# A change to a kernel

A Trainium2 kernel in raw Bass. Each change is traced through the code before it is run; then its result is given, and at the end why.

## The inputs

From the reference program:

~~~python
D_MODEL = 1024
BATCH = 1
SEQ = 256
DEPTH = 2
A_HEADS = 8
A_HEAD_DIM = 64
A_ROT_DIM = A_HEAD_DIM // 4
A_WIDTH = A_HEADS * A_HEAD_DIM
MOBA_BLOCK = 256
MOBA_TOPK = 3
MOBA_Q_CHUNK = 16
B_HEADS = 8
B_NOPE_DIM = 64
B_ROPE_DIM = 32
B_QK_DIM = B_NOPE_DIM + B_ROPE_DIM
B_V_DIM = 64
B_WIDTH = B_HEADS * B_V_DIM
B_Q_RANK = 384
B_KV_RANK = 256
ATTN_Q_BLOCK = 128
ROPE_THETA = 500000.0
N_BRANCH = 2
EPS = 1e-6
NEG = -1e30
D_FF = 2816
N_EXPERTS = 8
EXPERT_TOPK = 2
N_DENSE = (DEPTH + 1) // 2
N_MOE = DEPTH // 2
IN_SPLITS = (A_WIDTH, A_WIDTH, A_WIDTH, B_Q_RANK, B_KV_RANK, B_ROPE_DIM, N_BRANCH * D_MODEL)
IN_WIDTH = sum(IN_SPLITS)
SPLIT_IDX = tuple(int(v) for v in np.cumsum(IN_SPLITS)[:-1])
kernel_name = "hybrid_moba_mla_gated_moe_block"
_drawn_inputs = setup_inputs
def setup_inputs(seed: int = 0) -> dict:
    key = jax.random.key(seed)
    ks = jax.random.split(key, 24)
    f32 = jnp.float32
    def w(k, shape, fan_in):
        return jax.random.normal(k, shape, f32) * (fan_in ** -0.5)
    def g(k, shape):
        return 1.0 + 0.1 * jax.random.normal(k, shape, f32)
    return {
        "x": jax.random.normal(ks[0], (BATCH, SEQ, D_MODEL), f32),
        "attn_norm": g(ks[1], (DEPTH, D_MODEL)),
        "w_in": w(ks[2], (DEPTH, D_MODEL, IN_WIDTH), D_MODEL),
        "moba_q_norm": g(ks[3], (DEPTH, A_HEAD_DIM)),
        "moba_k_norm": g(ks[4], (DEPTH, A_HEAD_DIM)),
        "mla_cq_norm": g(ks[5], (DEPTH, B_Q_RANK)),
        "w_uq": w(ks[6], (DEPTH, B_Q_RANK, B_HEADS * B_QK_DIM), B_Q_RANK),
        "mla_ckv_norm": g(ks[7], (DEPTH, B_KV_RANK)),
        "w_ukv": w(ks[8], (DEPTH, B_KV_RANK, B_HEADS * (B_NOPE_DIM + B_V_DIM)), B_KV_RANK),
        "mla_q_norm": g(ks[9], (DEPTH, B_QK_DIM)),
        "mla_k_norm": g(ks[10], (DEPTH, B_QK_DIM)),
        "w_branch_a": w(ks[11], (DEPTH, A_WIDTH, D_MODEL), A_WIDTH),
        "w_branch_b": w(ks[12], (DEPTH, B_WIDTH, D_MODEL), B_WIDTH),
        "w_out": w(ks[13], (DEPTH, D_MODEL, D_MODEL), D_MODEL),
        "ffn_norm": g(ks[14], (DEPTH, D_MODEL)),
        "dense_w_gate_up": w(ks[15], (N_DENSE, D_MODEL, 2 * D_FF), D_MODEL),
        "dense_w_down": w(ks[16], (N_DENSE, D_FF, D_MODEL), D_FF),
        "router_w": w(ks[17], (N_MOE, D_MODEL, N_EXPERTS), D_MODEL),
        "expert_w_gate_up": w(ks[18], (N_MOE, N_EXPERTS, D_MODEL, 2 * D_FF), D_MODEL),
        "expert_w_down": w(ks[19], (N_MOE, N_EXPERTS, D_FF, D_MODEL), D_FF),
    }
def setup_inputs(seed=0):
    import zlib
    import numpy as np
    out = dict(_drawn_inputs(seed))
    spreads = {}
    factors = {}
    for name, (base, spread) in spreads.items():
        noise = np.random.default_rng([zlib.crc32(name.encode()), seed]).standard_normal(out[name].shape)
        drawn = base * np.exp(spread * noise) if base else spread * noise
        out[name] = __import__('jax').numpy.asarray(drawn.astype(out[name].dtype))
    for name, factor in factors.items():
        out[name] = (out[name] * factor).astype(out[name].dtype)
    return out
~~~

## The kernel

This version passes the check below. Parts that the changes do not touch are left out, as marked.

~~~python
import math
from contextlib import ExitStack
import numpy as np
import concourse.bass as bass
from concourse import mybir
F32 = mybir.dt.float32
F32R = mybir.dt.float32r
I32 = mybir.dt.int32
ALU = mybir.AluOpType
ACT = mybir.ActivationFunctionType
AX_X = mybir.AxisListType.X
P = 128
D = 1024
T = 256
NT = T // P
DT = D // P
DEPTH = 2
# ... lines 18 to 21 left out
A_DIM, A_ROT = 64, 16
B_NOPE, B_ROT, B_V = 64, 32, 64
# ... lines 24 to 33 left out
NEXP, TOPK = 8, 2
CAP = 128
PASSES = -(-T // CAP)
ITEMS = NEXP * PASSES
SLOTS = 4
SLOT = 3 * GROUP * DT
EXP_W = (512, 512, 512, 512, 384, 384)
EXP_AT = (0, 512, 1024, 1536, 2048, 2432)
EXP_G = len(EXP_W)
# ... lines 43 to 46 left out
PER_ITEM = 6 * EXP_G
# ... lines 48 to 53 left out
def unit_no(i, p):
    if isinstance(i, int) and i == 0:
        return p if p < 4 else p - 2
    return i * PER_ITEM + (p - 2)
# ... lines 58 to 61 left out
def unit_size(p):
    if p in (4, 5) or p % 6 > 3:
        lo, hi = pieces(EXP_G - 1 if p in (4, 5) else (p - 10) // 6)[p % 2]
        return (hi - lo) * D
    return 4 * EXP_W[p // 6]
def loads_of(i, p):
    if isinstance(i, int) and i == 0:
        return 16 * (unit_no(0, p) // E_RING + 1)
    return i * (16 * PER_ITEM // E_RING) + 16 * ((p - 2) // E_RING + 1)
CONST = {}
# ... lines 72 to 78 stand in the diff
def constants():
    c = np.zeros((P, NCONST), np.float32)
    def put(name, a):
        c[:, CONST[name][0]:CONST[name][1]] = a
# ... lines 83 to 89 left out
    for name, rot in (("a", A_ROT), ("b", B_ROT)):
        inv = (THETA ** (-np.arange(0, rot, 2, dtype=np.float64) / rot)).astype(np.float32)
        ang = (np.arange(T, dtype=np.float32)[:, None] * inv[None, :]).astype(np.float64)
        cos, sin = np.cos(ang), np.sin(ang)
        both = lambda a, b: np.concatenate([a, b], 1).reshape(NT, P, rot).transpose(1, 0, 2).reshape(P, NT * rot)
        put(f"cos_{name}", both(cos, cos))
# ... lines 96 to 101 stand in the diff
        self.bank, self.fill, self.free, self.done = bank, fill, free, done
    def at(self, i, fills, drains):
        return Tile(self.bank, i * fills + self.fill, i * drains + self.free, i * drains + self.done)
# ... lines 105 to 107 left out
    def use(self, bank, evacs=1, fills=1):
# ... lines 109 to 115 left out
class Slots:
    def __init__(self, n):
        self.frees, self.loads = [0] * n, [0] * n
        self.last = [None] * n
    def use(self, slot, dmas, tile_key=None):
        before = self.last[slot]
        self.loads[slot] += 16 * dmas
        if tile_key is None:
            self.frees[slot] += 1
            self.last[slot] = self.frees[slot]
# ... lines 126 to 132 stand in the diff
    MIX_LAST = {"low": ("ckv", 1), "q": ("q", 1), "k": ("k", 1), "v": ("v", 1), "up": ("ukv", 1, 1),
                "g0": ("gate", 1), "g1": ("gate", 3), "g2": ("gate", 5), "g3": ("gate", 7),
                "bra": ("br", DT - 1), "brb": ("br", DT - 1), "wo0": None, "wo1": ("wo", 1, 1)}
# ... lines 136 to 138 left out
            tile["hT", n, dp] = banks.turns(8, 2)
# ... lines 140 to 190 left out
        slots.last[DENSE_SLOTS[s]] = "dense"
# ... lines 192 to 198 left out
        for half in range(2):
            tile["dense", t, half] = banks.use(4 + 2 * t + half, 1, 0)
    plan_mixer(1)
    tile["route"] = banks.use(0)
# ... lines 203 to 211 left out
    with ExitStack() as ctx:
        def sb(name, shape, dt=F32):
            return ctx.enter_context(nc.sbuf_tensor(name, shape, dt))
        def sem(name):
            return ctx.enter_context(nc.semaphore(name))
        ps = [ctx.enter_context(nc.psum_tensor(f"ps{b}", [P, 512], F32)) for b in range(8)]
        x = sb("x_res", [P, NT, D])
        h = sb("h_scaled", [P, NT, D])
        MIX_COLS = 20224
        def placed(name, shape):
            addr = -(-nc.sbuf_base // 32) * 32
            return addr, sb(name, shape)
        ring0_at, ring0 = placed("ring0", [P, SLOT])
# ... lines 225 to 237 stand in the diff
        ss_x, rs_x = small[:, 0:2], small[:, 2:4]
        ss_low, rs_low = small[:, 4:8], small[:, 8:12]
# ... lines 240 to 245 left out
        top = [0]
        def part(n):
            top[0] += n
            return top[0] - n
# ... lines 250 to 275 left out
        top[0] = 0
        o_sg = o = part(NT * GROUP)
        sg = mix[:, o:o + NT * GROUP].rearrange("p (t c) -> p t c", t=NT)
        o_hff = o = part(NT * GROUP)
# ... lines 280 to 296 stand in the diff
            at[0] += 4 * math.prod(shape[1:])
            return t_
        hT_parts = [sr(f"hT_{p_}", [P, DT, T]) for p_ in ("hi", "lo")]
        w_hi, w_lo = ([sr(f"w_{p_}{q}", [P, UNIT]) for q in range(6)] for p_ in ("hi", "lo"))
        hffT_at = at[0]
# ... lines 302 to 309 stand in the diff
        assert exp_at + 8 * E_UNIT * E_SPLIT <= hffT_at
        def unit_at(r):
            return ring[1 + r // 3][:, (r % 3) * E_UNIT:(r % 3 + 1) * E_UNIT]
        eT = [nc.alloc_sbuf_tensor_at(f"eT_{p_}", [P, DT, CAP], F32R, offset=ring0_at + 4 * DT * CAP * n)
              for n, p_ in enumerate(("hi", "lo"))]
        g_row = ring[0][:, 2 * DT * CAP:2 * DT * CAP + D]
# ... lines 316 to 323 stand in the diff
        drained = [sem(f"bank{b}_drained") for b in range(8)]
        x_in = sem("x_in")
# ... lines 326 to 328 left out
        gcol_set = sem("gcol_set")
# ... lines 330 to 332 left out
        h_scaled = sem("h_scaled")
# ... lines 334 to 364 left out
        e_turned_hi = sem("e_turned_hi")
        e_turned = sem("e_turned")
# ... lines 367 to 378 stand in the diff
        route_in = sem("route_in")
        route_exp = sem("route_exp")
        sel_bits = sem("sel_bits")
        route_ready = sem("route_ready")
        items_known = sem("items_known")
        sel_ready = sem("sel_ready")
        staged = sem("staged")
        dve_step = sem("dve_step")
        out_done = sem("out_done")
# ... lines 388 to 391 left out
        def w_view(slot, kts, cols, at=0):
# ... lines 393 to 396 left out
        GL = 2 * DT + 5
# ... lines 398 to 403 left out
        def _(sp):
            def rows(ap):
                return ap.rearrange("(k p) c -> p k c", p=P)
            def until_free(slot, before):
                if isinstance(before, int):
                    sp.wait_ge(freed[slot], before)
                elif before == "dense":
                    sp.wait_ge(split_ready, UNITS)
                elif before is not None:
                    sp.wait_ge(filled[tile[before].bank], tile[before].fill)
            def load_mixer(l, names):
                w_in = a["w_in"][l]
                for name in names:
# ... lines 417 to 432 left out
                    for dst, src in parts:
                        sp.dma_start(dst, src).then_inc(loaded[slot], 16)
            def load_gate_up(slot, gate_up, j):
                dst = ring[slot][:, 0:2 * GU].rearrange("p (k s c) -> p k s c", k=DT, s=2)
                for n in range(2):
                    sp.dma_start(dst[:, :, n, :], rows(gate_up[:, bass.ds(j * GROUP + n * DFF, GROUP)])).then_inc(
                        loaded[slot], 16)
            def load_down(slot, down, j):
                sp.dma_start(w_view(slot, GROUP // P, D, 2 * GU), rows(down[bass.ds(j * GROUP, GROUP), :])).then_inc(
                    loaded_down[slot], 16)
            sp.dma_start(x[:, :, :], a["x"][0].rearrange("(t p) c -> p t c", p=P)).then_inc(x_in, 16)
            load_mixer(0, MIX[:1])
            sp.wait_ge(gain_in, 16 * GAIN_ROW_DMAS)
            sp.wait_ge(const_in, 16)
            sp.wait_ge(route_in, 16 * 5)
# ... lines 448 to 455 left out
            def split(n):
                sp.wait_ge(split_ready, n)
# ... lines 458 to 469 left out
            def load_up(i, p, e, j, piece, first):
# ... lines 471 to 474 left out
                sp.dma_start(dst, rows(src)).then_inc(unit_in[r], 16)
            def load_dn(r, e, j, piece):
                lo, hi = pieces(j)[piece]
                dst = unit_at(r)[:, 0:(hi - lo) * D].rearrange("p (k c) -> p k c", k=hi - lo)
                src = a["expert_w_down"][0, e][EXP_AT[j] + lo * P:EXP_AT[j] + hi * P, :]
                sp.dma_start(dst, rows(src)).then_inc(unit_in[r], 16)
            def ring_free(i, p):
# ... lines 482 to 486 left out
                if isinstance(n, int) and n == E_RING:
                    until_free(0, exp_before[0])
                    sp.dma_start(g_row, a["ffn_norm"][DEPTH - 1].partition_broadcast(P)).then_inc(g_row_in, 16)
                sp.wait_ge(e_split, n + (1 - E_RING))
# ... lines 491 to 507 left out
            sp.wait_ge(items_known, 1)
            last = sp.value_load(last_item[0:1, 0:1], min_val=NEXP - 1, max_val=ITEMS - 1)
            with sp.If(last > NEXP - 1):
                for k in range(1, PASSES):
                    load_item(k * NEXP, 0, NEXP - 1)
                    with sp.Fori(1, NEXP) as e:
                        load_item(e + k * NEXP, e, e - 1)
# ... lines 515 to 525 stand in the diff
                pe.wait_ge(drained[t.bank], t.free)
            def start(t):
# ... lines 528 to 536 left out
                    t_ = tile["hT", n, dp]
# ... lines 538 to 545 left out
                    evacuated(tile["hT", n, dp])
# ... lines 547 to 551 left out
            def mixer(l):
# ... lines 553 to 604 left out
                def q_k(k):
                    if k < HEADS:
                        lo = (k % 2) * A_DIM
# ... lines 608 to 789 left out
                t_ = tile["route"]
# ... lines 791 to 812 left out
            def gate_up_e(i, j, first):
                w = EXP_W[j]
                if not (first and j == 0):
                    pe.wait_ge(hid_done, i * EXP_G + j)
                for piece in range(4):
                    p = up_at(j) + piece
                    pe.wait_ge(e_split, unit_no(i, p) + 1)
                    q = split_of(p, first)
                    for kk in range(4):
                        kt = 4 * (piece % 2) + kk
                        last = three_e(ps[piece // 2][:, 0:w], [part_[:, kt, :] for part_ in eT], q,
                                       slice(kk * w, (kk + 1) * w), kt == 0, kt == DT - 1)
                    last.then_inc(e_used, 1)
# ... lines 826 to 832 stand in the diff
                    for b in range(lo, hi):
                        for half in range(2):
                            at = (b - lo) * D + half * 512
                            last = three_e(ps[4 + half][:, :], [part_[:, b, :] for part_ in e_hidT], split_of(p, first),
                                           slice(at, at + 512), j + b == 0, False)
                    last.then_inc(e_used, 1)
            def down_last(i):
                pe.wait_ge(e_turned, i * EXP_G)
                for piece, (lo, hi) in enumerate(pieces(EXP_G - 1)):
                    p = dn_pos(EXP_G - 1) + piece
                    pe.wait_ge(e_split, unit_no(i, p) + 1)
# ... lines 844 to 849 left out
            def turn_e(i, j, first):
                pe.wait_ge(hid_done, i * EXP_G + (j + 1))
                if not (first and j == 0):
                    pe.wait_ge(e_turned, i * EXP_G + j)
# ... lines 854 to 902 stand in the diff
                for half in range(2):
                    for piece, (lo, hi) in enumerate(pieces(EXP_G - 1)):
                        for b in range(lo, hi):
                            at = (b - lo) * D + half * 512
# ... lines 907 to 928 stand in the diff
            pe.wait_ge(items_known, 1)
            last = pe.value_load(last_item[0:1, 0:1], min_val=NEXP - 1, max_val=ITEMS - 1)
            with pe.If(last > NEXP - 1):
# ... lines 932 to 935 left out
        def _(act):
            def full(t_):
                act.wait_ge(filled[t_.bank], t_.fill)
            act.dma_start(cst[:, :], a["consts"]).then_inc(const_in, 16)
            for name, w, n in (("attn", "attn_norm", DT), ("ffn", "ffn_norm", DT), ("cq", "mla_cq_norm", 3),
                               ("ckv", "mla_ckv_norm", 2)):
                r = DEPTH * G0[name]
                act.dma_start(gcol_rows[r:r + DEPTH * n, :], a[w].rearrange("l (r c) -> (l r) c", c=P)).then_inc(gain_in, 16)
# ... lines 944 to 948 left out
            def copy_out(dst, t_, src):
                act.copy(dst, src).then_inc(drained[t_.bank], 1)
# ... lines 951 to 954 left out
                    t_ = tile["hT", n, dp]
# ... lines 956 to 964 left out
            def copy_high_e(i, p, first=False):
# ... lines 966 to 970 left out
                act.copy(e_hi[q][:, 0:m], unit_at(r)[:, 0:m]).then_inc(e_hi_ready, 1)
            def mixer(l):
# ... lines 973 to 995 left out
                for j, rs in enumerate(((0, 1), (2,), (3, 4))):
                    t_ = tile["lowT", l, j]
                    full(t_)
                    for n, r in enumerate(rs):
                        g = gain(l, "cq", r) if r < 3 else gain(l, "ckv", r - 3)
                        act.mul(lowT[:, r, :], ps[t_.bank][:, n * T:(n + 1) * T], g).then_inc(drained[t_.bank], 1)
# ... lines 1002 to 1069 left out
                for j in range(4):
                    part_ = both[:, :, j * 2 * T:(j + 1) * 2 * T]
                    act.activation(part_, part_, ACT.Sigmoid).then_inc(gate_ready, 1)
                if l == DEPTH - 1:
                    act.wait_ge(merged_ready, DT * DEPTH)
# ... lines 1075 to 1092 left out
            def copy_high(q, slot, before, load):
# ... lines 1094 to 1097 left out
                act.copy(w_hi[q][:, :], ring[slot][:, q * UNIT:(q + 1) * UNIT]).then_inc(hi_ready, 1)
            def silu(tiles, used):
                act.wait_ge(unit_used, used)
                for t, t_ in enumerate(tiles):
                    act.activation(sg[:, t, :], ps[t_.bank][:, 0:GROUP], ACT.Silu).then_inc(silu_done, 1)
            def turned_high(t_, tiles):
                full(t_)
                act.copy(hffT[0][:, :, 0:tiles * P], view(t_.bank, 2, T)[:, :, 0:tiles * P]).then_inc(turned_hi, 1)
# ... lines 1106 to 1137 left out
            act.wait_ge(gcol_set, 2)
            mixer(0)
            dense()
            for t in range(NT):
                for half in range(2):
# ... lines 1143 to 1148 stand in the diff
                for g in range(2):
                    act.wait_ge(gath_done, i * 2 + (g + 1))
                    act.copy(eT[0][:, 4 * g:4 * g + 4, :], view(6 + g, 4, CAP)).then_inc(gath_hi, 1)
            def silu_e(i, j, first):
                act.wait_ge(e_used, unit_no(i, up_at(j) + 1) + 1)
                if not (first and j == 0):
                    act.wait_ge(hid_done, i * EXP_G + j)
                act.activation(e_act[:, 0:EXP_W[j]], ps[0][:, 0:EXP_W[j]], ACT.Silu).then_inc(e_silu, 1)
# ... lines 1157 to 1166 stand in the diff
                turns = {(9 if first and j == 0 else up_at(j) + 9): j for j in range(EXP_G - 1)}
                for p in order:
# ... lines 1169 to 1172 left out
                    if p == 0:
                        if not first:
                            act.wait_ge(e_used, i * PER_ITEM - 4)
                        gathered(i)
# ... lines 1177 to 1190 stand in the diff
                    act.wait_ge(unit_in[r], i * (16 * PER_ITEM // E_RING) + 16 * PER_ITEM // E_RING)
# ... lines 1192 to 1198 stand in the diff
            act.wait_ge(items_known, 1)
            last = act.value_load(last_item[0:1, 0:1], min_val=NEXP - 1, max_val=ITEMS - 1)
# ... lines 1201 to 1205 left out
        def _(dve):
            steps = [0]
            def step(ins):
                steps[0] += 1
                ins.then_inc(dve_step, 1)
                dve.wait_ge(dve_step, steps[0])
            def full(t_):
                dve.wait_ge(filled[t_.bank], t_.fill)
            def norm(n, l, gain_name, parts=False):
                dve.wait_ge(norm_rstd, n + 1)
                for t in range(NT):
                    dve.tensor_scalar(h[:, t, :], x[:, t, :], rs_x[:, t:t + 1], None, ALU.mult).then_inc(h_scaled, 1)
                if parts:
                    for dp in range(DT // 2):
                        t_ = tile["hT", n, dp]
                        dve.wait_ge(gathered_hi, 2 * dp + 2)
                        for j in range(2):
                            m = 2 * dp + j
                            dve.scalar_tensor_tensor(
                                out=hT_parts[1][:, m, :], in0=view(t_.bank, 2, T)[:, j, :], scalar=gain(l, gain_name, m),
                                in1=hT_parts[0][:, m, :].bitcast(F32), op0=ALU.mult, op1=ALU.subtract).then_inc(
                                drained[t_.bank], 1)
                    return
                for dp in range(0, DT // 2, 2):
                    t_ = tile["hT", n, dp]
                    full(t_)
                    for j in range(2):
                        dve.tensor_scalar(hT[:, 2 * dp + j, :], view(t_.bank, 2, T)[:, j, :],
                                          gain(l, gain_name, 2 * dp + j), None, ALU.mult).then_inc(drained[t_.bank], 1)
            def head_pieces(l, w):
# ... lines 1236 to 1238 left out
                lo = B_NOPE if branch_b else 0
# ... lines 1240 to 1265 left out
            def mixer(l):
                norm(2 * l, l, "attn")
                dve.wait_ge(low_rstd, l + 1)
                for t in range(NT):
                    for j, (lo, hi) in enumerate(((0, Q_RANK), (Q_RANK, Q_RANK + KV_RANK))):
                        t_ = tile[("cq", "ckv")[j], l, t]
                        dve.wait_ge(drained[t_.bank], t_.done)
                        dve.tensor_scalar(low[:, t, lo:hi], low[:, t, lo:hi], rs_low[:, 2 * t + j:2 * t + j + 1], None,
                                          ALU.mult).then_inc(low_scaled, 1)
# ... lines 1275 to 1292 left out
                def softmax_max(k):
# ... lines 1294 to 1298 left out
                    ins = dve.scalar_tensor_tensor(out=sc[:, k % 2, :], in0=ps[t_.bank][:, 0:3 * P], scalar=scale,
# ... lines 1300 to 1323 left out
                for m in range(DT):
# ... lines 1325 to 1329 left out
                    ins = dve.tensor_tensor(pair, view(t_.bank, 2, T), gates, ALU.mult)
                    ins.then_inc(drained[t_.bank], 1)
                    dve.wait_ge(drained[t_.bank], t_.done)
                    dve.tensor_tensor(merged[:, m, :], pair[:, 0, :], pair[:, 1, :], ALU.add).then_inc(merged_ready, 1)
# ... lines 1334 to 1340 left out
            def low_of_unit(no, r, q, m):
                dve.wait_ge(e_hi_ready, no)
                dve.tensor_tensor(e_lo[q][:, 0:m], unit_at(r)[:, 0:m], e_hi[q][:, 0:m].bitcast(F32),
                                  ALU.subtract).then_inc(e_split, 1)
            def split_low_e(i, p, first=False):
                low_of_unit(unit_no(i, p) + 1, ring_of(p, first), split_of(p, first), unit_size(p))
            def add_to_x(*key):
                for t in range(NT):
                    for half in range(2):
# ... lines 1350 to 1352 left out
                        xs = x[:, t, half * 512:(half + 1) * 512]
                        dve.tensor_tensor(xs, xs, ps[t_.bank][:, :], ALU.add).then_inc(drained[t_.bank], 1)
            def split_low(q, slot, n, at):
                dve.wait_ge(hi_ready, n + (at + 1))
                dve.tensor_tensor(w_lo[q][:, :], ring[slot][:, q * UNIT:(q + 1) * UNIT], w_hi[q][:, :].bitcast(F32),
                                  ALU.subtract).then_inc(split_ready, 1)
            def hidden(tiles, n_silu):
                for t, t_ in enumerate(tiles):
                    dve.wait_ge(silu_done, n_silu + t)
                    dve.tensor_tensor(hff[:, t, :], sg[:, t, :], ps[t_.bank][:, GROUP:2 * GROUP], ALU.mult).then_inc(
                        drained[t_.bank], 1)
            def turned_low(t_, n_turned, tiles):
                dve.wait_ge(turned_hi, n_turned)
                cols = slice(0, tiles * P)
                dve.tensor_tensor(hffT[1][:, :, cols], view(t_.bank, 2, T)[:, :, cols], hffT[0][:, :, cols].bitcast(F32),
                                  ALU.subtract).then_inc(drained[t_.bank], 1)
# ... lines 1369 to 1397 left out
            dve.wait_ge(gcol_set, 1)
            dve.tensor_copy(gcol[:, :], ps[7][:, 0:2 * GL]).then_inc(gcol_set, 1)
            dve.wait_ge(gcol_set, 2)
            mixer(0)
            dense()
# ... lines 1403 to 1414 stand in the diff
            other = lg.unsqueeze(2).broadcast_to([P, NT, NEXP, NEXP])
            own = lg.unsqueeze(3).broadcast_to([P, NT, NEXP, NEXP])
# ... lines 1417 to 1424 left out
            dve.tensor_tensor(less, lg, r2[0].unsqueeze(2).broadcast_to([P, NT, NEXP]), ALU.subtract).then_inc(route_ready, 1)
# ... lines 1426 to 1437 left out
            step(dve.tensor_scalar(r2[5][:, 0:1], r2[4][:, 0:1], float(NEXP - 1), None, ALU.add))
            dve.tensor_copy(last_item[0:1, 0:1], r2[5][0:1, 0:1]).then_inc(items_known, 1)
# ... lines 1440 to 1461 stand in the diff
                    cols = slice(4 * g, 4 * g + 4)
                    dve.tensor_tensor(eT[1][:, cols, :], view(6 + g, 4, CAP), eT[0][:, cols, :].bitcast(F32),
                                      ALU.subtract).then_inc(gath_lo, 1)
            def hidden_e(i, j, used):
                dve.wait_ge(e_silu, i * EXP_G + (j + 1))
                dve.wait_ge(e_used, used)
                w = EXP_W[j]
                dve.tensor_tensor(e_hid[:, 0:w], e_act[:, 0:w], ps[1][:, 0:w], ALU.mult).then_inc(hid_done, 1)
            def turned_low_e(no, blocks):
# ... lines 1471 to 1486 stand in the diff
                        continue
                    if not (first and p < E_SPLIT):
# ... lines 1489 to 1493 left out
                    if p == 3 and not first:
                        turned_low_e(i * EXP_G, BLOCKS[-1])
# ... lines 1496 to 1530 stand in the diff
            last = dve.value_load(last_item[0:1, 0:1], min_val=NEXP - 1, max_val=ITEMS - 1)
            with dve.If(last > NEXP - 1):
# ... lines 1533 to 1536 left out
        def _(pool):
# ... lines 1538 to 1549 left out
            for l in range(DEPTH):
# ... lines 1551 to 1554 left out
                for w in range(4):
# ... lines 1556 to 1563 left out
                        last.then_inc(kr_placed, 1)
                    pool.wait_ge(sq_used, 4 * l + w + 1)
# ... lines 1566 to 1578 stand in the diff
    nc = _bacc.Bacc("TRN2", target_bir_lowering=False, num_devices=1)
    arrays = {n: np.ascontiguousarray(inputs[n]) for n in _INS}
# ... lines 1581 to 1584 left out
~~~

## The check

Each version is built for the chip and then run in the instruction-level simulator with its race detector on. The run must end, and the outputs must be finite and agree with the reference within bounds. A version can fail by a data race, a semaphore race, a deadlock, NaN or inf, wrong values, a read of memory that it has not written, or a refusal by the build. The simulator fills memory that was never written with NaN and refuses most reads of bytes that still belong to an earlier tile.

## Change 1, to the kernel above

~~~diff
--- before.py
+++ after.py
@@ -72,7 +72,7 @@
 _at = 0
 for _name, _n in (("ident", P), ("mask", 3 * P), ("earlier", P), ("ones", P), ("slot_no", CAP),
                   ("cos_a", NT * A_ROT), ("sin_a", NT * A_ROT), ("cos_b", NT * B_ROT),
-                  ("sin_b", NT * B_ROT), ("lower8", NEXP * NEXP)):
+                  ("sin_b", NT * B_ROT), ("lower8", NEXP * NEXP), ("token", NT), ("spare", 1)):
     CONST[_name] = (_at, _at + _n)
     _at += _n
 NCONST = _at
@@ -96,6 +96,8 @@
         put(f"sin_{name}", both(-sin, sin))
     e = np.arange(NEXP)
     put("lower8", (e[None, :] < e[:, None]).reshape(1, -1))
+    put("token", 1.0 + i[:, None] + P * np.arange(NT)[None, :])
+    put("spare", 1.0 + T + i[:, None])
     return c
 class Tile:
     def __init__(self, bank, fill, free, done):
@@ -126,7 +128,7 @@
         else:
             self.last[slot] = tile_key
         return slot, before, self.loads[slot]
-def trunk(nc, a, out):
+def trunk(nc, a, out, h_rows, acc):
     banks, slots = Banks(8), Slots(SLOTS)
     MIX = ["low", "q", "k", "v", "up", "g0", "g1", "g2", "g3", "bra", "brb", "wo0", "wo1"]
     MIX_DMAS = {"up": 2}
@@ -225,13 +227,13 @@
         ring = [ring0] + [sb(f"ring{s}", [P, SLOT]) for s in range(1, SLOTS)]
         hT_at, hT = placed("hT", [P, DT, T])
         cst = sb("cst", [P, NCONST])
-        gcol_rows = sb("gcol_rows", [2 * (2 * DT + 5), P])
         gcol = sb("gcol", [P, 2 * (2 * DT + 5)])
         g_heads = sb("g_heads", [P, DEPTH, 2 * A_DIM + 2 * B_DIM])
         router = sb("router", [P, DT, NEXP])
         small = sb("small", [P, 212])
         half_neg = sb("half_neg", [P, 16])
         mix_at, mix = placed("mix", [P, MIX_COLS])
+        gcol_rows = mix[0:2 * (2 * DT + 5), MIX_COLS - P:MIX_COLS]
         def con(name):
             return cst[:, CONST[name][0]:CONST[name][1]]
         ident = con("ident")
@@ -280,17 +282,19 @@
         hff = mix[:, o:o + NT * GROUP].rearrange("p (t c) -> p t c", t=NT)
         o = part(NT * CAP)
         sel = mix[:, o:o + NT * CAP].rearrange("p (t c) -> p t c", t=NT)
-        o = part(4 * (ITEMS + 2))
-        route = mix[:, o:o + 4 * (ITEMS + 2)].rearrange("p (q i) -> p q i", q=4)
-        o = part(8)
-        stage, stage_g = mix[:, o:o + 4], mix[:, o + 4:o + 8]
-        o = part(16 * 8)
-        r16 = [mix[:, o + 16 * j:o + 16 * j + 16].rearrange("p (t e) -> p t e", t=NT) for j in range(8)]
+        o = part(6 * (ITEMS + 2))
+        route = mix[:, o:o + 6 * (ITEMS + 2)].rearrange("p (q i) -> p q i", q=6)
+        o = part(16)
+        stage = mix[:, o:o + 6]
+        empty = mix[:, o + 6:o + 7]
+        gate_next, gate_now = mix[:, o + 7:o + 8], mix[:, o + 8:o + 9]
+        o = part(16 * 5)
+        r16 = [mix[:, o + 16 * j:o + 16 * j + 16].rearrange("p (t e) -> p t e", t=NT) for j in range(5)]
         o = part(2 * 128)
         r128 = [mix[:, o + 128 * j:o + 128 * j + 128].rearrange("p (t e j) -> p t e j", t=NT, e=NEXP) for j in range(2)]
         o = part(16)
         r2 = [mix[:, o + 2 * j:o + 2 * j + 2] for j in range(8)]
-        at = [mix_at + 4 * top[0]]
+        at = [-(-(mix_at + 4 * top[0]) // 32) * 32]
         exp_at = at[0]
         def sr(name, shape):
             t_ = nc.alloc_sbuf_tensor_at(name, shape, F32R, offset=at[0])
@@ -302,8 +306,10 @@
         hffT = [sr(f"hffT_{p_}", [P, GROUP // P, T]) for p_ in ("hi", "lo")]
         selT = sr("selT", [CAP, T])
         zero = sr("zero", [P, P])
+        rows_from, rows_next, rows_now = (nc.alloc_sbuf_tensor_at(n_, [CAP, 1], I32, offset=at[0] + 32 * (j + 1))
+                                          for j, n_ in enumerate(("rows_from", "rows_next", "rows_now")))
         last_item = nc.alloc_sbuf_tensor_at("last_item", [1, 1], I32, offset=at[0])
-        at[0] += 4
+        at[0] += 128
         assert at[0] <= mix_at + 4 * MIX_COLS, (at[0], mix_at + 4 * MIX_COLS)
         e_hi, e_lo = ([nc.alloc_sbuf_tensor_at(f"e_{p_}{q}", [P, E_UNIT], F32R, offset=exp_at + 4 * E_UNIT * (E_SPLIT * n + q))
                        for q in range(E_SPLIT)] for n, p_ in enumerate(("hi", "lo")))
@@ -316,8 +322,7 @@
         e_act = mix[:, o_sg:o_sg + 512]
         e_hid = mix[:, o_hff:o_hff + 512]
         e_hidT = [t_[:, :, :].rearrange("p a c -> p (a c)").rearrange("p (b c) -> p b c", c=CAP) for t_ in hffT]
-        ye = [nc.alloc_sbuf_tensor_at(f"ye_{p_}", [CAP, D], F32R, offset=hT_at + 4 * D * n)
-              for n, p_ in enumerate(("hi", "lo"))]
+        x_rows, y_rows = h[:, 0, :], h[:, 1, :]
         loaded = [sem(f"slot{s}_loaded") for s in range(SLOTS)]
         freed = [sem(f"slot{s}_freed") for s in range(SLOTS)]
         filled = [sem(f"bank{b}_filled") for b in range(8)]
@@ -367,12 +372,15 @@
         gath_done = sem("gath_done")
         gath_hi = sem("gath_hi")
         gath_lo = sem("gath_lo")
-        selT_done = sem("selT_done")
-        selT_out = sem("selT_out")
-        ye_hi = sem("ye_hi")
-        ye_lo = sem("ye_lo")
-        scat_done = sem("scat_done")
-        scat_added = sem("scat_added")
+        h_out = sem("h_out")
+        acc_in = sem("acc_in")
+        meta_done = sem("meta_done")
+        meta_next = sem("meta_next")
+        meta_now = sem("meta_now")
+        empty_set = sem("empty_set")
+        rows_in = sem("rows_in")
+        y_out = sem("y_out")
+        rows_added = sem("rows_added")
         zero_set = sem("zero_set")
         g_row_in = sem("g_row_in")
         h_gained = sem("h_gained")
@@ -515,11 +523,9 @@
             for piece in range(2):
                 sp.wait_ge(e_split, last * PER_ITEM + (PER_ITEM + piece - 1 - E_RING))
                 load_dn(ring_of(piece, False), NEXP - 1, EXP_G - 1, piece)
-            for half in range(2):
-                cols = slice(half * 512, (half + 1) * 512)
-                sp.wait_ge(scat_added, last * 4 + (2 * half + 2))
-                sp.dma_start(out[0].rearrange("(t p) c -> p t c", p=P)[:, :, cols], x[:, :, cols]).then_inc(out_done, 16)
-            sp.wait_ge(out_done, 32)
+            sp.wait_ge(rows_added, last * 16 + 16)
+            sp.dma_start(out[0], acc[0:T, :]).then_inc(out_done, 16)
+            sp.wait_ge(out_done, 16)
         @block.tensor
         def _(pe):
             def fill(t):
@@ -826,7 +832,7 @@
             def down_e(i, j, first):
                 pe.wait_ge(e_turned, i * EXP_G + (j + 1))
                 if j == 0 and not first:
-                    pe.wait_ge(ye_lo, i * 2)
+                    pe.wait_ge(y_out, i * 2)
                 for piece, (lo, hi) in enumerate(pieces(j)):
                     p = dn_pos(j) + piece
                     pe.wait_ge(e_split, unit_no(i, p) + 1)
@@ -854,49 +860,32 @@
                 for b in range(BLOCKS[j]):
                     last = pe.transpose(ps[2][:, b * P:(b + 1) * P], e_hid[:, b * P:(b + 1) * P], ident)
                 last.then_inc(turn_done, 1)
-            def gather_e(i, next_no):
-                pe.wait_ge(sel_ready, next_no)
+            def places(no):
+                pe.wait_ge(sel_ready, no)
+                for t in range(NT):
+                    last = pe.matmul(ps[3][:, 0:2], sel[:, t, :], stage[:, 2 + 2 * t:4 + 2 * t], start=t == 0, stop=t == NT - 1)
+                last.then_inc(meta_done, 1)
+            def turn_rows(arrived_):
+                pe.wait_ge(rows_in, arrived_)
                 for g in range(2):
                     for m in range(4):
-                        for t in range(NT):
-                            last = pe.matmul(ps[6 + g][:, m * CAP:(m + 1) * CAP], h[:, t, (4 * g + m) * P:(4 * g + m + 1) * P],
-                                             sel[:, t, :], start=t == 0, stop=t == NT - 1)
+                        last = pe.transpose(ps[6 + g][:, m * CAP:(m + 1) * CAP], x_rows[:, (4 * g + m) * P:(4 * g + m + 1) * P],
+                                            ident)
                     last.then_inc(gath_done, 1)
-                for t in range(NT):
-                    last = pe.transpose(ps[3][:, t * P:(t + 1) * P], sel[:, t, :], ident)
-                last.then_inc(selT_done, 1)
-            def scatter_e(t, half, bank):
-                for n, part_ in enumerate(ye):
-                    last = pe.matmul(ps[bank][:, :], selT[:, t * P:(t + 1) * P], part_[:, half * 512:(half + 1) * 512],
-                                     start=n == 0, stop=n == 1)
-                last.then_inc(scat_done, 1)
             def item(i, first=False):
                 pe.wait_ge(gath_lo, i * 2 + 2)
                 gate_up_e(i, 0, first)
                 if not first:
                     down_last(i)
                 turn_e(i, 0, first)
-                gate_up_e(i, 1, first)
-                if not first:
-                    pe.wait_ge(ye_lo, i * 2)
-                    pe.wait_ge(selT_out, i)
-                    for half in range(2):
-                        scatter_e(0, half, 6 + half)
-                down_e(i, 0, first)
-                turn_e(i, 1, first)
-                if not first:
-                    pe.wait_ge(scat_added, i * 4 - 2)
-                    for half in range(2):
-                        scatter_e(1, half, 6 + half)
-                for j in range(2, EXP_G):
+                for j in range(1, EXP_G):
                     gate_up_e(i, j, first)
                     down_e(i, j - 1, first)
                     turn_e(i, j, first)
+                    if j == 2:
+                        places(i + 2)
                     if j == EXP_G - 2:
-                        if not first:
-                            pe.wait_ge(scat_added, i * 4)
-                        pe.wait_ge(selT_out, i + 1)
-                        gather_e(i, i + 2)
+                        turn_rows(i * 16 + 32)
             def finish_items(i):
                 pe.wait_ge(e_turned, i * EXP_G + EXP_G)
                 pe.wait_ge(e_split, i * PER_ITEM + PER_ITEM)
@@ -907,22 +896,17 @@
                             last = three_e(ps[4 + half][:, :], [part_[:, b, :] for part_ in e_hidT],
                                            split_of(piece, False), slice(at, at + 512), False, b == BLOCKS[-1] - 1)
                     last.then_inc(e_used, 1)
-                pe.wait_ge(selT_out, i + 1)
-                for half in range(2):
-                    pe.wait_ge(ye_lo, i * 2 + (half + 1))
-                    for t in range(NT):
-                        scatter_e(t, half, (6, 7, 0, 1)[2 * half + t])
             pe.wait_ge(const_in, 16)
             pe.wait_ge(gain_in, 16 * GAIN_ROW_DMAS)
-            pe.transpose(ps[7][:, 0:2 * GL], gcol_rows[:, :], ident[0:2 * GL, 0:2 * GL]).then_inc(gcol_set, 1)
+            pe.transpose(ps[7][:, 0:2 * GL], gcol_rows, ident[0:2 * GL, 0:2 * GL]).then_inc(gcol_set, 1)
             mixer(0)
             dense()
             mixer(1)
             routing()
             for b in range(8):
                 pe.wait_ge(drained[b], bank_done[b])
-            pe.wait_ge(h_gained, NT)
-            gather_e(0, 1)
+            places(1)
+            turn_rows(16)
             item(0, True)
             with pe.Fori(1, NEXP) as i:
                 item(i)
@@ -1143,6 +1127,11 @@
                     t_ = tile["dense", t, half]
                     act.wait_ge(drained[t_.bank], t_.done)
             mixer(1)
+            for r in range(2):
+                rows_ = acc[0:T, :].rearrange("(t p) c -> p t c", p=P) if r == 0 else acc[T:T + CAP, :]
+                act.dma_start(rows_, x[:, :, :] if r == 0 else x[:, 0, :]).then_inc(acc_in, 16)
+            act.wait_ge(h_gained, NT)
+            act.dma_start(h_rows.rearrange("(t p) c -> p t c", p=P), h[:, :, :]).then_inc(h_out, 16)
             act.wait_ge(route_ready, 1)
             act.activation(r16[4], r16[1], ACT.Exp).then_inc(route_exp, 1)
             def gathered(i):
@@ -1157,10 +1146,11 @@
             def turned_high_e(no, blocks):
                 act.wait_ge(turn_done, no)
                 act.copy(e_hidT[0][:, 0:blocks, :], view(2, blocks, CAP)).then_inc(e_turned_hi, 1)
-            def results(used):
+            def results(now, used):
+                act.wait_ge(meta_now, now)
                 for half in range(2):
                     act.wait_ge(e_used, used[half])
-                    act.copy(ye[0][:, half * 512:(half + 1) * 512], ps[4 + half][:, :]).then_inc(ye_hi, 1)
+                    act.mul(y_rows[:, half * 512:(half + 1) * 512], ps[4 + half][:, :], gate_now).then_inc(y_out, 1)
             def item(i, first=False):
                 order = [p for p in range(PER_ITEM) if not (first and p in (4, 5))]
                 silus = {(7 if first and j == 0 else up_at(j) + 5): j for j in range(EXP_G)}
@@ -1177,14 +1167,9 @@
                     if p == 3 and not first:
                         turned_high_e(i * EXP_G, BLOCKS[-1])
                     if p == 9 and not first:
-                        results([unit_no(i, 5) + 1] * 2)
+                        results(i, [unit_no(i, 5) + 1] * 2)
                     if p in turns:
                         turned_high_e(i * EXP_G + (turns[p] + 1), BLOCKS[turns[p]])
-                    if p == 17:
-                        if not first:
-                            act.wait_ge(scat_done, i * 4)
-                        act.wait_ge(selT_done, i + 1)
-                        act.copy(selT[:, :], ps[3][:, 0:T]).then_inc(selT_out, 1)
             def finish_items(i):
                 for piece in range(2):
                     r, q, m = ring_of(piece, False), split_of(piece, False), unit_size(4 + piece)
@@ -1192,7 +1177,7 @@
                     act.wait_ge(e_used, i * PER_ITEM + (PER_ITEM + piece - 1 - E_SPLIT))
                     act.copy(e_hi[q][:, 0:m], unit_at(r)[:, 0:m]).then_inc(e_hi_ready, 1)
                 turned_high_e(i * EXP_G + EXP_G, BLOCKS[-1])
-                results([i * PER_ITEM + (PER_ITEM - 1), i * PER_ITEM + PER_ITEM])
+                results(i + 1, [i * PER_ITEM + (PER_ITEM - 1), i * PER_ITEM + PER_ITEM])
             item(0, True)
             with act.Fori(1, NEXP) as i:
                 item(i)
@@ -1403,12 +1388,15 @@
             dve.wait_ge(unit_used, UNITS)
             add_to_x("dense")
             mixer(1)
+            dve.wait_ge(g_row_in, 16)
+            for t in range(NT):
+                dve.tensor_tensor(h[:, t, :], h[:, t, :], g_row, ALU.mult).then_inc(h_gained, 1)
             t_ = tile["route"]
             full(t_)
-            dve.memset(route[:, 0:2, 0:1], -1.0)
-            dve.memset(route[:, 2:4, 0:1], 0.0)
             dve.memset(route[:, 0:2, ITEMS + 1:ITEMS + 2], -1.0)
-            dve.memset(route[:, 2:4, ITEMS + 1:ITEMS + 2], 0.0)
+            dve.memset(route[:, 2:6, ITEMS + 1:ITEMS + 2], 0.0)
+            for t in range(NT):
+                dve.tensor_copy(route[:, 2 + 2 * t, 0:ITEMS + 1], con("token")[:, t:t + 1].broadcast_to([P, ITEMS + 1]))
             lg, less, tmp16, chosen, ex = r16[0], r16[1], r16[2], r16[3], r16[4]
             dve.tensor_copy(lg, view(t_.bank, NT, NEXP)).then_inc(drained[t_.bank], 1)
             dve.wait_ge(drained[t_.bank], t_.done)
@@ -1440,22 +1428,35 @@
             for k in range(PASSES):
                 lo = 1 + k * NEXP
                 dve.tensor_scalar(route[:, 0:2, lo:lo + NEXP], tmp16, -1.0 - k * CAP, None, ALU.add)
-                last = dve.tensor_copy(route[:, 2:4, lo:lo + NEXP], ex)
+                for t in range(NT):
+                    last = dve.tensor_copy(route[:, 3 + 2 * t, lo:lo + NEXP], ex[:, t, :])
             step(last)
             dve.sem_inc(drained[t_.bank], 1)
             slot_no = con("slot_no")
             def stage_item(staged_, column, n_staged):
                 dve.tensor_copy(staged_, route[:, :, bass.ds(column, 1)].rearrange("p q i -> p (q i)")).then_inc(staged, 1)
                 dve.wait_ge(staged, n_staged)
+            def places_now(added):
+                if added is not None:
+                    dve.wait_ge(rows_added, added)
+                dve.tensor_copy(rows_now[:, :], rows_next[:, :])
+                dve.tensor_copy(gate_now, gate_next).then_inc(meta_now, 1)
+            def places_next(no):
+                dve.wait_ge(meta_done, no)
+                step_places(dve.tensor_scalar(empty, ps[3][:, 0:1], 0.0, con("spare"), ALU.is_equal, ALU.mult), no)
+                dve.scalar_tensor_tensor(out=rows_next[:, :], in0=ps[3][:, 0:1], scalar=-1.0, in1=empty, op0=ALU.add, op1=ALU.add)
+                dve.tensor_scalar(rows_from[:, :], ps[3][:, 0:1], -1.0, 0.0, ALU.add, ALU.max)
+                dve.tensor_copy(gate_next, ps[3][:, 1:2]).then_inc(meta_next, 1)
+            def step_places(ins, no):
+                ins.then_inc(empty_set, 1)
+                dve.wait_ge(empty_set, no)
             def one_hot(column, n_staged):
                 stage_item(stage, column, n_staged)
                 for t in range(NT):
                     last = dve.tensor_scalar(sel[:, t, :], slot_no, stage[:, t:t + 1], None, ALU.is_equal)
                 last.then_inc(sel_ready, 1)
             one_hot(1, 1)
-            dve.wait_ge(g_row_in, 16)
-            for t in range(NT):
-                dve.tensor_tensor(h[:, t, :], h[:, t, :], g_row, ALU.mult).then_inc(h_gained, 1)
+            places_next(1)
             def gathered(i):
                 for g in range(2):
                     dve.wait_ge(gath_hi, i * 2 + (g + 1))
@@ -1471,16 +1472,6 @@
                 dve.wait_ge(e_turned_hi, no)
                 dve.tensor_tensor(e_hidT[1][:, 0:blocks, :], view(2, blocks, CAP), e_hidT[0][:, 0:blocks, :].bitcast(F32),
                                   ALU.subtract).then_inc(e_turned, 1)
-            def results(no, half):
-                dve.wait_ge(ye_hi, no)
-                cols = slice(half * 512, (half + 1) * 512)
-                dve.tensor_tensor(ye[1][:, cols], ps[4 + half][:, :], ye[0][:, cols].bitcast(F32),
-                                  ALU.subtract).then_inc(ye_lo, 1)
-            def add_scatter(no, t, half, bank):
-                dve.wait_ge(scat_done, no)
-                xs = x[:, t, half * 512:(half + 1) * 512]
-                dve.scalar_tensor_tensor(out=xs, in0=ps[bank][:, :], scalar=stage_g[:, 2 + t:3 + t], in1=xs,
-                                         op0=ALU.mult, op1=ALU.add).then_inc(scat_added, 1)
             def item(i, first=False):
                 for p in range(PER_ITEM):
                     if first and p in (4, 5):
@@ -1496,35 +1487,21 @@
                     if p == (8 if first else 6):
                         hidden_e(i, 0, unit_no(i, 3) + 1)
                     if p == 9:
-                        if not first:
-                            for half in range(2):
-                                results(i * 2 + (half - 1), half)
                         turned_low_e(i * EXP_G + 1, BLOCKS[0])
                     if p > 9 and p % 6 == 0 and p < PER_ITEM:
                         hidden_e(i, p // 6 - 1, unit_no(i, p - 3) + 1)
-                    if p == 12 and not first:
-                        stage_item(stage_g, i, i * 2 + 1)
-                        add_scatter(i * 4 - 3, 0, 0, 6)
-                        add_scatter(i * 4 - 2, 0, 1, 7)
+                    if p == 12:
+                        one_hot(i + 2, i + 2)
                     if p > 9 and p % 6 == 3:
                         turned_low_e(i * EXP_G + p // 6, BLOCKS[p // 6 - 1])
-                    if p == 15 and not first:
-                        add_scatter(i * 4 - 1, 1, 0, 6)
-                        add_scatter(i * 4, 1, 1, 7)
                     if p == 20:
-                        dve.wait_ge(selT_done, i + 1)
-                        one_hot(i + 2, i * 2 + 2)
+                        places_now(None if first else i * 16)
+                        places_next(i + 2)
             def finish_items(i):
                 low_of_unit(i * PER_ITEM + (PER_ITEM - 1), ring_of(0, False), split_of(0, False), unit_size(4))
                 hidden_e(i, EXP_G - 1, unit_no(i, up_at(EXP_G - 1) + 3) + 1)
                 low_of_unit(i * PER_ITEM + PER_ITEM, ring_of(1, False), split_of(1, False), unit_size(5))
                 turned_low_e(i * EXP_G + EXP_G, BLOCKS[-1])
-                stage_item(stage_g, i + 1, i * 2 + 3)
-                for half in range(2):
-                    results(i * 2 + (half + 1), half)
-                for half in range(2):
-                    for t in range(NT):
-                        add_scatter(i * 4 + (2 * half + t + 1), t, half, (6, 7, 0, 1)[2 * half + t])
             item(0, True)
             with dve.Fori(1, NEXP) as i:
                 item(i)
@@ -1566,13 +1543,41 @@
                     rstd(rs_h[:, w, :], ss_h[:, w, :], [(0, 16, B_DIM if w >= 2 else A_DIM)], head_ms, 4 * l + w + 1,
                          head_rstd)
                 norm(2 * l + 1)
+            def fetch(no):
+                pool.wait_ge(meta_next, no)
+                pool.indirect_dma_start(x_rows, None, h_rows, bass.IndirectOffsetOnAxis(rows_from[:, :], 0)).then_inc(rows_in, 16)
+            def add_rows(y_no):
+                pool.wait_ge(y_out, y_no)
+                pool.indirect_dma_start(acc, bass.IndirectOffsetOnAxis(rows_now[:, :], 0), y_rows, None,
+                                        compute_op=ALU.add).then_inc(rows_added, 16)
+            pool.wait_ge(h_out, 16)
+            fetch(1)
+            pool.wait_ge(acc_in, 32)
+            def add_item(i):
+                if i:
+                    pool.wait_ge(rows_added, 16 * i)
+                add_rows(2 * i + 2)
+            def fetch_item(i):
+                pool.wait_ge(gath_done, 2 * i)
+                fetch(i + 1)
+            for i in range(1, NEXP + 1):
+                fetch_item(i)
+                add_item(i - 1)
+            pool.wait_ge(items_known, 1)
+            last = pool.value_load(last_item[0:1, 0:1], min_val=NEXP - 1, max_val=ITEMS - 1)
+            with pool.If(last > NEXP - 1):
+                for i in range(NEXP + 1, ITEMS + 1):
+                    fetch_item(i)
+                    add_item(i - 1)
 _INS = ["x", "attn_norm", "w_in", "moba_q_norm", "moba_k_norm", "mla_cq_norm", "w_uq", "mla_ckv_norm", "w_ukv",
         "mla_q_norm", "mla_k_norm", "w_branch_a", "w_branch_b", "w_out", "ffn_norm", "dense_w_gate_up",
         "dense_w_down", "router_w", "expert_w_gate_up", "expert_w_down"]
 def build(nc, shapes):
     args = {n: nc.dram_tensor(f"in_{n}_dram", s, F32, kind="ExternalInput").ap() for n, s in shapes.items()}
     out = nc.dram_tensor("out_dram", (1, T, D), F32, kind="ExternalOutput").ap()
-    trunk(nc, args, out)
+    h_rows = nc.dram_tensor("h_rows_dram", (T, D), F32, kind="Internal").ap()
+    acc = nc.dram_tensor("acc_rows_dram", (T + CAP, D), F32, kind="Internal").ap()
+    trunk(nc, args, out, h_rows, acc)
 def kernel(**inputs):
     import concourse.bacc as _bacc
     from concourse.bass_utils import run_bass_kernel_spmd as _run
~~~

### Trace

1. Hunks in order.
 - Constants gain "token" (NT columns) and "spare" (1 column).
 - `trunk` gains DRAM `h_rows` and `acc`.
 - `gcol_rows` moves into the last 128 columns of `mix`.
 - `route` has 6 rows, `stage` 6 columns; `empty`, `gate_next`, `gate_now` are new; `r16` shrinks to 5; `at` is rounded to 32.
 - Three I32 tiles `rows_from/next/now` are added, and `ye` becomes `x_rows`, `y_rows`, which are views of `h`.
 - The semaphores for selT, ye and scat go; nine new ones come.
 - SP writes `out` from `acc`.
 - PE: `places` (bank 3), `turn_rows` (banks 6, 7); scatter is removed.
 - ACT: DMAs to `acc` and `h_rows`; `results` scales into `y_rows`.
 - DVE: the gain moves before routing; `places_now`, `places_next`; `one_hot` at p 12.
 - Pool: indirect fetch and accumulate-add loops.

2. Token encoding. For slot s, PE computes ps[3][s, 0:2] = sum over t of sel[:, t, s] times (token, gate). `put("token", 1.0 + i[:, None] + P * np.arange(NT)[None, :])` gives 1..256, so an empty slot gives 0. `i` comes from an unprinted line of `constants`; the "earlier" and "mask" constants suggest arange(P), but its definition is not visible. `rows_from` = max(0-1, 0) = 0 for an empty slot. `rows_next` = -1 + 1·(257+s) = 256+s: a spare row of `acc`, which has T+CAP = 384 rows, so 256+127 = 383 is in bounds. For a filled slot it is token-1. Indices are unique within one DMA, as repeated destination rows would need. fp32 matmul products by 0 and 1 on integers up to 256 keep the integer.

3. `route` rows against `stage`. Rows 0, 1 hold positions; row 2+2t the token; row 3+2t the gate. `stage[:, 2 + 2*t:4 + 2*t]` is (token, gate) of t: right. Sentinel column ITEMS+1 = 17 holds -1 and zeros; column 0 is no longer set except for tokens. Reads are columns 1 (`one_hot(1, 1)`) and i+2, at most 15+2 = 17. Column 0 is never read. Token writes cover 0..16; gates cover 1..16. Good.

4. `stage` reuse. At p 12 of item i, `one_hot(i + 2, i + 2)` rewrites `stage` and `sel`. Their reader on PE is `places(i+1)`. For i=0 DVE ran `places_next(1)`, which waits `meta_done` 1; for i≥1 `places_next(i + 1)` ran at p 20 of item i-1. So the reads are complete. Within `one_hot`, `staged` counts one per item: 1, 2, 3, ... matching `n_staged` = i+2. `sel_ready` i+2 matches `places(i + 2)`. The PE wait of `sel_ready` also covers `stage`, since DVE waited on `staged`.

5. Bank 3. `places` writes ps[3] at j == 2 of item i; the earlier readers are `places_next(i+1)`'s four reads. Does PE wait for them? `places(no)` waits `sel_ready` no, incremented by `one_hot` later on DVE after `places_next(i+1)`. The last read `tensor_copy(gate_next, ps[3][:, 1:2])` increments `meta_next`; DVE has no wait on it, but the queue is strict FIFO and `stage_item` waits on `staged`, an increment of a later DVE instruction. The read of ps[3] by `tensor_scalar(rows_from...)` is also earlier. Completion in order on DVE is what this order depends on. Bank 3 is otherwise unused by `gate_up_e` (0, 1), `turn_e` (2) and `down_e` (4, 5). In the initial `places(1)`, the drained waits on all banks stand before it. Closed.

6. `places_next` on same-engine hazards. `step_places(..., no)` increments `empty_set` once per item and waits for no: ordered before the next instruction. `rows_next` is overwritten at p 20 of item i right after `places_now` copies it with no wait between: write after read on one FIFO engine. The reverse, `places_now` at item i reading `rows_next` written by `places_next(i+1)` an item earlier, has many `dve_step`-free but semaphored instructions between: the `staged` wait of p 12 is on a later DVE instruction. Likewise `gate_next`. For item 0, `places_now(None)` reads what `places_next(1)` wrote; `one_hot(2, 2)` and its `staged` wait stand between. Closed.

7. `gate_now` and `rows_now` readers. `places_now` at item i sets item i's values, since `places_next(i+1)` held item i (column i+1). The readers of the previous values: Pool's add of item i-1 (`rows_now`) is ordered by `rows_added` 16·i. Adds so far: add_item(0..i-1) give 16·i. ACT's `results` of item i-1 read `gate_now`; Pool waited `y_out` 2i, so `rows_added` 16·i follows it. `results(i, ...)` at p 9 of item i waits `meta_now` i: item i-1's `places_now` is the i-th increment. Finish: `results(i + 1)` with i = last. Good.

8. Does `rows_added` at p 20 of item i deadlock? Add i-1 needs `y_out` 2i, from ACT at p 9 of item i, after `e_used` unit 5. Pool order: fetch_item(i) then add_item(i-1). `fetch_item(i)` waits `gath_done` 2i and `meta_next` i+1. `gath_done` 2i comes from `turn_rows` of item i-1 (the first call yields 2, so item i-1 yields up to 2(i+1)). So at fetch i, `gath_done` 2i means the calls before item i-1's, and `meta_next` i+1 is item i-1's p 20. So fetch for item i delivers `rows_in` 16(i+1), which `turn_rows` in item i-1 awaits: `i*16+32` with i→i-1 is 16(i+1). Match. First trip: `turn_rows(16)`, fetch(1); item 0 awaits 32, Pool fetch_item(1) needs `gath_done` 2 and `meta_next` 2. Consistent. Add i-1 then runs during item i, before p 20 and the next fetch. No cycle there.

9. Pool's last trips. The static loop runs i = 1..8, so fetch for 8 happens in item 7 and add 7 in finish (if last = 7). Item 7's `turn_rows` needs 16·8+... = 7·16+32 = 144 = 9 fetches: fetch(1) plus 8. Match. If last = 15, fetches 9..16 bring 17, and 15·16+32 = 272 = 17·16. Match. The DVE If covers items 8..15. Pool's If runs after add_item(7), which needs `y_out` 16: in the last = 15 case that comes from item 8 on ACT at p 9, which does not need Pool until p 20. `items_known` is set once. Does the Pool `value_load` of `last_item` order? It waits on `items_known`. In sum the final wait, `rows_added` last·16+16, equals 128 or 256. Closed.

10. `x_rows` and `y_rows` aliasing `h`. Fetch(1) overwrites h[:, 0, :] after `h_out` 16, which covers the store of h; `h_rows` reads follow it in DRAM. Are there other readers of `h`? routing on PE read h via `hT` transposes before the gain. The gain now precedes `full(route)`: `dve.tensor_tensor(h[:, t, :], h[:, t, :], g_row, ...)` overwrites `h` in place after only `g_row_in` 16. Are PE's transposes of `h` for the routing norm (`norm(2*l+1)`, n = 3) finished? Formerly the multiplication came after `full(route)`, whose fill follows PE's routing matmuls. Now what closes it?

11. The DVE lines before the moved gain: `mixer(1)` ends in unprinted lines (1334 to 1340). `norm(n, ..., parts)` waits `gathered_hi` per dp when `parts` is set, and `gathered_hi` comes from ACT after `full(t_)`: PE has then finished transposing every block for dp = 0..3. The FFN norm with parts=True, or the alternative waiting `full` for dp 0 and 2 only, would sit in those lines. For a routing at fp32 precision hT_parts is the evident consumer (`hT_parts` hi and lo), which makes DVE handle dp 3 after `gathered_hi` 8. In that branch every transpose of `h` is done before DVE goes on. Which branch is called for n = 3 is in left-out lines; even the other branch waits on dp 2 only. The suspicion rests on unseen code and counts little.

12. `g_row` at that moment: SP loads it at `n == E_RING` after `until_free(0, exp_before[0])`. `g_row` sits in ring[0] and SP's turn needs `e_split` nothing before; its load lies after units 0..E_RING-1. The units lie in ring slots 1..3, each awaiting its last mixer use (`exp_before`), none awaiting routing. `eT` shares ring0 but ends at 2·DT·CAP. SP's route to it needs PE's use of the ring slots in mixer(1) only. DVE has finished mixer(1). No cycle shows.

13. `gcol_rows` in `mix`, columns 20096..20223. ACT DMAs gains there at the start; PE transposes; mixer(0) might write these columns. `mixer` on ACT and DVE waits `gcol_set` 2, after the transpose. PE's mixer writes PSUM only. SP `load_mixer` writes ring. A `zero` memset or such in unprinted lines could touch `mix`, with `zero` near the tail: at[0] asserts to the end of `mix`. Unprinted placement decides whether `zero` (in the tail) is written before the transpose; `rows_*` are written late. Pool lines 1538 to 1549 are left out.

14. Operand legality. `rows_from` placed at at[0]+32, +64, +96, `at` += 128, asserted. DVE writes I32 from fp32: converted like `last_item`. `tensor_scalar(empty, ps[3][:,0:1], 0.0, con("spare"), is_equal, mult)`: immediate plus pointer, one PSUM input. `scalar_tensor_tensor` takes PSUM in0 and SBUF in1. fp32 `sel` and `stage` matmul with N=2 is plain fp32. Pool indirect accumulate is SWDGE, fp32. `act.mul` with a [P,1] scale is used by the passing code too (`act.mul(lowT...)`, g).

15. `y_rows` reuse: ACT writes it at item i; the previous add must have read it. `results(i)` waits `meta_now` i, from `places_now` in item i-1, which waited `rows_added` 16(i-1): add i-2 done. Closed. For the first `results` (i=1), `y_rows` = h[:, 1, :]; the store from it: `h_out` was awaited by Pool before fetch(1), then PE, then ACT. Good. PE's `pe.wait_ge(y_out, i * 2)` frees banks 4, 5.

16. `x_rows` reuse: fetch i+1 waits `gath_done` 2i, so transposes are done. Banks 6, 7: `turn_rows` in item i overwrites them; `item` waited `gath_lo` i·2+2 first. Good. ACT's `acc` DMA reads `x` after `mixer(1)` on ACT: does ACT wait for DVE's last add to `x`? The final norm on ACT or Pool (`norm(2*l+1)`) needs all of x; the later `h_gained` wait is after the DMA. Earlier, ACT's mixer tail with n = 3 reads the `hT` tiles, which follow h, which follows `norm_rstd`, hence the whole of x. Line 955 shows `tile["hT", n, dp]` on ACT. Closed by data flow.

17. Accumulate against its seed: `pool.wait_ge(acc_in, 32)` precedes adds; spare rows get finite x. Consecutive adds wait `rows_added` 16·i. Out waits for all adds.

18. Forecast. The arithmetic, counts and reuse trace through without a fault. The riskiest access is the in-place gain on `h` before `full(t_)`, most likely closed by `dve.wait_ge(gathered_hi, 2 * dp + 2)`; next is `gcol_rows` in the mixer arena, held by `act.wait_ge(gcol_set, 2)` and its DVE twin. A pass is expected, with a race as the residual risk.

Verdict before the run: it passes the check (chance of passing: 70 in 100).

### Result

The version failed with a data race.

~~~text
RaceCondition: Single-core race (core 0)
WRITE(h_scaled) without proper synchronization with prior op READ(h_scaled) which is PE instruction #1954, but this WRITE is only synchronized with PE instructions through #1953.
Prior Instruction I-2828 :  PE Matmult wait:S[bank5_drained]>=23 out=[dt.float32@ps5_set:[[512, 128], [1, 128]]] in=[dt.float32@cst_set:[[1155, 128], [1, 128]], dt.float32@h_scaled_set+768:[[2048, 128], [1, 128]]] start_tensor_calc=True stop_tensor_calc=True is_transpose=True tile_size=(128, 128) tile_position=(0, 0) 
Current Instruction I-6762 : DVE TensorTensor wait:S[g_row_in]>=16 out=[dt.float32@h_scaled_set:[[2048, 128], [1, 1024]]] in=[dt.float32@h_scaled_set:[[2048, 128], [1, 1024]], dt.float32@ring0_set+2048:[[6144, 128], [1, 1024]]] op=AluOpType.mult  update:S[h_gained]++1
~~~

## Trying a fix

Step 10 found this write and step 11 discounted it. Read #1954 transposes block 6 (`h_scaled_set+768`), in dp 3; I-6762 waits only for `g_row_in` and DVE's sync ends at #1953. The gain must follow PE's last `h` read: `full(t_)` on "route", formerly ahead of it, supplies that.

~~~diff
--- before.py
+++ after.py
@@ -1389,9 +1389,9 @@
             add_to_x("dense")
             mixer(1)
+            t_ = tile["route"]
+            full(t_)
             dve.wait_ge(g_row_in, 16)
             for t in range(NT):
                 dve.tensor_tensor(h[:, t, :], h[:, t, :], g_row, ALU.mult).then_inc(h_gained, 1)
-            t_ = tile["route"]
-            full(t_)
             dve.memset(route[:, 0:2, ITEMS + 1:ITEMS + 2], -1.0)
             dve.memset(route[:, 2:6, ITEMS + 1:ITEMS + 2], 0.0)
~~~

The routing matmuls follow every transpose of `h` in PE's queue, so their fill covers the whole of dp 3. The printed part of PE waits for no `h_gained`, so no cycle appears, and no count or address changes. ACT still stores `h` after both gains. The new row traffic has not yet run: a second race or an indirect DMA fault may lie behind this one, though the traced `meta_next`, `rows_in` and `rows_added` counts agree. Chance of passing: 76 in 100.

The patched version passed the check.

The run confirms that the gain behind `full(t_)` is ordered after PE's reads of `h`, and that no second fault shows in the check; the patched version was not run on a chip. The patch cures the fault. It orders the gain after the routing matmuls too, where for this race the end of dp 3 would have been enough. That the fill of "route" follows every transpose rests on left-out lines.

## Why change 1 failed

The deciding rule, that a write must be ordered after another engine's earlier read, is the message's. Before the change the multiply stood behind `full(t_)`, filled by later work in PE's order, and the Trainium skill's TensorE page has MATMULs complete in program order. The skill's architecture page calls unsynced access a real hazard, so a result on the chip could be wrong, likely through router inputs already carrying the gain (not run).

The trace in hindsight. Step 11 went wrong. Step 10 asked the right question of the moved write, and step 11 even noted that "the other branch waits on dp 2 only". It then leaned on `parts=True`, calling `hT_parts` "the evident consumer", and let the suspicion count little.

The printed branches speak against that comfort. `dve.wait_ge(gathered_hi, 2 * dp + 2)` does not scale with n, so its highest value is always 8. If the dense layer's norm had already used it, a second use would be met by old counts and order nothing. The plain branch makes DVE wait for dp 0 and 2 only, and likely leaves dp 3 to another engine. In either case the printed DVE waits do not cover dp 3, and the message, which has DVE synchronised only through #1953, agrees; the diff visibly takes the write out from behind `full(t_)`. Step 18 then named `gathered_hi` as the closing line without that check. The patched version passed with the write back behind that wait.

Step 8 also first credits `gath_done` 2i to item i-1; that call ends at 2(i+1), as its own parenthesis says. Its conclusion stands. Step 6 says that `rows_next` is overwritten after `places_now` copies it "with no wait between"; `dve.wait_ge(meta_done, no)` and the `empty_set` wait of `step_places` stand between, so its order is firmer than the step says.

To carry over. When an in-place write moves above a wait, list every compute instruction on another engine that reads those bytes and that the wait covered, and find, for the last of them on each engine, a wait that orders the write after it, directly or through a chain of waits. A helper that waits on alternate groups only, or on counts that do not grow with its call number, may leave the last group uncovered.
